# A change to a kernel

A Trainium2 kernel in raw Bass. Each change is traced through the code before it is run; then its result is given, and at the end why.

## The inputs

From the reference program:

~~~python
D_MODEL = 1024
BATCH = 1
SEQ = 512
DEPTH = 1
CHUNK = 64
Q_BLOCK = 128
EPS = 1e-6
H_A = 4
DH_A = 64
W_A = H_A * 2 * DH_A
H_B = 8
DH_B = 64
W_B = H_B * DH_B
H_I = 4
D_I = 64
TOPK_MAX = 256
N_MEM = 256
H_X = 4
DH_X = D_MODEL // H_X
N_GROUPS = 4
EXP_PER_GROUP = 8
N_EXPERTS = N_GROUPS * EXP_PER_GROUP
TOP_K_INNER = 2
D_EXPERT = 512
MOE_BLOCK = 256
IN_WIDTHS = (H_A * 2 * DH_A, H_A * 2 * DH_A, H_A * 2 * DH_A, H_B * DH_B, DH_B, DH_B, H_I * D_I, D_I, H_I)
D_IN = sum(IN_WIDTHS)
IN_SPLITS = tuple(sum(IN_WIDTHS[:i + 1]) for i in range(len(IN_WIDTHS) - 1))
kernel_name = "hybrid_diff_dsa_hiermoe_block"
_drawn_inputs = setup_inputs
def setup_inputs(seed: int = 0) -> dict:
    key = jax.random.key(seed)
    ks = jax.random.split(key, 32)
    def nrm(k, shape, scale):
        return jax.random.normal(k, shape, jnp.float32) * scale
    def gain(k, shape):
        return 1.0 + 0.02 * jax.random.normal(k, shape, jnp.float32)
    L, D = DEPTH, D_MODEL
    return {
        "x": nrm(ks[0], (BATCH, SEQ, D), 1.0),
        "mem": nrm(ks[1], (BATCH, N_MEM, D), 1.0),
        "mix_norm": gain(ks[2], (L, D)),
        "w_in": nrm(ks[3], (L, D, D_IN), D ** -0.5),
        "lam_q1": nrm(ks[4], (L, DH_A), 0.1),
        "lam_k1": nrm(ks[5], (L, DH_A), 0.1),
        "lam_q2": nrm(ks[6], (L, DH_A), 0.1),
        "lam_k2": nrm(ks[7], (L, DH_A), 0.1),
        "diff_subln": gain(ks[8], (L, 2 * DH_A)),
        "w_branch_a": nrm(ks[9], (L, W_A, D), W_A ** -0.5),
        "w_branch_b": nrm(ks[10], (L, W_B, D), W_B ** -0.5),
        "w_gate": nrm(ks[11], (L, D, 2 * D), D ** -0.5),
        "b_gate": nrm(ks[12], (L, 2 * D), 0.02),
        "w_out": nrm(ks[13], (L, D, D), D ** -0.5),
        "cross_norm": gain(ks[14], (L, D)),
        "mem_norm": gain(ks[15], (L, D)),
        "w_cq": nrm(ks[16], (L, D, D), D ** -0.5),
        "w_ckv": nrm(ks[17], (L, D, 2 * D), D ** -0.5),
        "w_co": nrm(ks[18], (L, D, D), D ** -0.5),
        "ffn_norm": gain(ks[19], (L, D)),
        "w_group": nrm(ks[20], (L, D, N_GROUPS), D ** -0.5),
        "b_group": nrm(ks[21], (L, N_GROUPS), 0.01),
        "w_router": nrm(ks[22], (L, D, N_EXPERTS), D ** -0.5),
        "b_router": nrm(ks[23], (L, N_EXPERTS), 0.01),
        "w1": nrm(ks[24], (L, N_EXPERTS, D, D_EXPERT), D ** -0.5),
        "w3": nrm(ks[25], (L, N_EXPERTS, D, D_EXPERT), D ** -0.5),
        "w2": nrm(ks[26], (L, N_EXPERTS, D_EXPERT, D), D_EXPERT ** -0.5),
        "final_norm": gain(ks[27], (D,)),
    }
def setup_inputs(seed=0):
    import zlib
    import numpy as np
    out = dict(_drawn_inputs(seed))
    spreads = {}
    factors = {'lam_q2': 2.759,
     'b_gate': 4.429,
     'cross_norm': 6.169,
     'mem_norm': 8.0,
     'b_group': 56.736,
     'b_router': 33.808,
     'final_norm': 9.706,
     'ffn_norm': 8.0}
    for name, (base, spread) in spreads.items():
        noise = np.random.default_rng([zlib.crc32(name.encode()), seed]).standard_normal(out[name].shape)
        drawn = base * np.exp(spread * noise) if base else spread * noise
        out[name] = __import__('jax').numpy.asarray(drawn.astype(out[name].dtype))
    for name, factor in factors.items():
        out[name] = (out[name] * factor).astype(out[name].dtype)
    return out
~~~

## The kernel

This version passes the check below. Parts that the changes do not touch are left out, as marked.

~~~python
import collections
import math
import concourse.bass as bass
from concourse import mybir
EPS = 1e-6
D = 1024
SEQ = 512
P = 128
KT = D // P
TT = SEQ // P
CHUNK = 64
H_A, DH_A = 4, 64
H_B, DH_B = 8, 64
# ... lines 14 to 16 left out
MT = N_MEM // P
H_X = 4
DH_X = D // H_X
# ... lines 20 to 36 left out
def build(nc, x, mem, mix_norm, w_in, lam_q1, lam_k1, lam_q2, lam_k2, diff_subln, w_branch_a, w_branch_b,
# ... lines 38 to 65 left out
    eraw = [at(f"eraw{s}", [P, 2 * WCH], f32, a) for s, a in enumerate(E_SLOTS)]
# ... lines 67 to 72 left out
    xf = at("xf", [P, TT, D], f32, R_A, 16 * KB)
    gates = at("gates", [P, 2 * KT, SEQ], f32, R_B)
    junk_raw = at("junk_raw", [P, D], f32, R_RAW, 44 * KB)
    junk_c = at("junk_c", [P, D], f32, R_C, 36 * KB)
    hn = at("hn", [P, TT, D], f32, R_B)
    qc_hi, qc_lo = (at(f"qc_{n}", [P, 2, 2, SEQ], f32r, R_B, 8 * KB * i) for i, n in enumerate(("hi", "lo")))
# ... lines 79 to 92 left out
    mrow = at("mrow", [P, MT, D], f32, R_C)
# ... lines 94 to 97 left out
    vc_hi = at("vc_hi", [P, MT, D], f32r, R_C, 32 * KB)
    vc_lo = at("vc_lo", [P, MT, D], f32r, R_RAW, 24 * KB)
    oT_hi = at("oT_hi", [P, KT, SEQ], f32r, R_C, 16 * KB)
    fT = at("fT", [P, KT, SEQ], f32, R_C, 16 * KB)
    gain_o = at("gain_o", [P, D], f32, R_C, 4 * KB)
# ... lines 103 to 112 left out
    xrow = at("xrow", [P, TT, D], f32, R_H)
    ya = at("ya", [P, TT, 512], f32, R_H)
    h = at("h", [P, TT, D], f32, R_H)
    blk = at("blk", [P, D], f32, R_C, 16 * KB)
# ... lines 117 to 121 left out
    Yh = at("Yh", [P, D], f32r, R_C)
    Yl = at("Yl", [P, D], f32r, R_C, 32 * KB)
    S = at("S", [P, SEQ], f32r, R_C, 39 * KB)
    h_hi = at("h_hi", [P, TT, D], f32r, E_SLOTS[7])
    h_lo = at("h_lo", [P, TT, D], f32r, E_SLOTS[8])
    o_rows = at("o_rows", [P, TT, D], f32, E_SLOTS[6])
# ... lines 128 to 135 left out
    junk_t = at("junk_t", [P, D], f32, R_C, 8 * KB)
# ... lines 137 to 141 left out
    Yo = at("Yo", [BLK, D], f32, R_C, 28 * KB)
# ... lines 143 to 149 left out
    slot_i, low_i = (at(n, [P, TOPK * TT], i32, R_C, 23 * KB + 32 * i) for i, n in enumerate(("slot_i", "low_i")))
    low_f, pair_f = (at(n, [P, TOPK * TT], f32, R_C, 23 * KB + 64 + 32 * i) for i, n in enumerate(("low_f", "pair_f")))
# ... lines 152 to 185 left out
    ss = small("ss", [P, 16])
    rs = small("rs", [P, 16])
    nw = small("nw", [P, 16])
    vv = small("vv", [P, 16])
    sqr = small("sqr", [P, 16])
# ... lines 191 to 237 left out
    xrows = nc.dram_tensor("xrows", (SEQ, D), f32).ap()
    ps = [nc.alloc_psum_tensor(f"ps{b}", [P, 512], f32) for b in range(8)]
# ... lines 240 to 252 left out
        for half in (0, 1):
# ... lines 254 to 272 left out
    CH_CV = [tm_chunks(wckv, D + 512 * n) for n in (0, 1)]
# ... lines 274 to 280 left out
    for n, (_, parts) in enumerate(chunks):
# ... lines 282 to 404 left out
    steps += [("norm", "h2"), ("rank",), ("x_at",)]
    use, fills = {}, [0]
    def fill(*key):
        use[key] = (fills[0] % 8, fills[0] // 8)
# ... lines 409 to 438 left out
    bank_uses = [max([n + 1 for b, n in use.values() if b == bank] or [0]) for bank in range(8)]
    sem = nc.alloc_semaphore
# ... lines 441 to 451 left out
    n_sum, n_mean, n_root, n_out = (sem(n) for n in ("norm_sum", "norm_mean", "norm_root", "norm_out"))
# ... lines 453 to 459 left out
    onehots, route_in, route_exp = sem("onehots"), sem("route_in"), sem("route_exp")
    slots_done = sem("slots_done")
    dve_chain, act_chain, pool_chain = sem("dve_chain"), sem("act_chain"), sem("pool_chain")
    blk_loaded, xt_done, xt_kept, e_wused = sem("blk_loaded"), sem("xt_done"), sem("xt_kept"), sem("e_wused")
    sg_done, gg_done, h_done, turned, ht_kept = sem("sg_done"), sem("gg_done"), sem("h_done"), sem("turned"), sem("ht_kept")
    y_half, yh_kept, yl_kept, s_done = sem("y_half"), sem("yh_kept"), sem("yl_kept"), sem("s_done")
    comb_made, comb_added = sem("comb_made"), sem("comb_added")
    over_loaded, over_pe, over_act, over_dve = (sem(f"over_{n}") for n in ("loaded", "pe", "act", "dve"))
    xf_pooled = sem('xf_pooled')
    xf_stored, x_tab, x_found = sem("xf_stored"), sem("x_tab"), sem("x_found")
    diag_made, rows_made, gate_tab, gates_found = sem("diag_made"), sem("rows_made"), sem("gate_tab"), sem("gates_found")
    rows_spread = sem("rows_spread")
    cleared = sem("cleared")
    over_seen, over_clear, over_tab, over_chain = sem("over_seen"), sem("over_clear"), sem("over_tab"), sem("over_chain")
    over_found, over_x, over_link = sem("over_found"), sem("over_x"), sem("over_link")
    over_read = sem("over_read")
    last_loaded = [sem(f"last_loaded{i}") for i in (0, 1)]
    odd_spread, pairs_known, x_halves, x_firsts = (sem(n) for n in ("odd_spread", "pairs_known", "x_halves", "x_firsts"))
    u_half, gain_halved, out_done = (sem(n) for n in ("u_half", "gain_halved", "out_done"))
    out_scaled = [sem(f"out_scaled{t}") for t in range(TT)]
# ... lines 480 to 486 stand in the diff
        NORM_NO[name] = roots[0] + 1
        roots[0] += {"x": TT // 2, "h2": TT, "out": TT // 2}.get(name, 1)
        NORMS[name] = tiles
        OUT_UPTO[name] = sum(NORMS.values())
        SUM_UPTO[name] = sum(n for a, n in NORMS.items() if a != "ya")
    T_NO = {}
    for s in steps:
        if s[0] in ("xT", "yT", "mT", "cT") or s[0] == "av" and UNITS[s[1]][0] == "B":
            T_NO[s] = len(T_NO) + 1
    def kv(qt):
        return P * (qt + 1)
    halves = [s[1] for s in steps if s[0] == "tm" and s[3] == 0]
    def used_when(n):
        if n in halves:
            return half_used, halves.index(n) + 1
        if n - 1 in halves:
            key = ("tm", n - 1, (MT if n - 1 in CH_CV else TT) - 1)
        elif n == CH_VBWI:
            key = ("vbwi",)
        elif n == CH_K:
# ... lines 507 to 521 left out
    W_AT = {ec: n for n, ec in enumerate(SEQ_W)}
# ... lines 523 to 527 left out
    LOADS, PLACE, LAST_OF = [], {}, {}
    dmas, took = collections.Counter(), [0]
    def take(units, pieces=(None,)):
        slot, half = took[0] // 2 % NS, took[0] % 2
# ... lines 532 to 536 left out
        for i, ec in enumerate(units):
# ... lines 538 to 553 left out
    REFILL = next(n for n, load in enumerate(LOADS) if load[-1])
# ... lines 555 to 564 left out
    LANE_BANK = [7, 3]
    LANE_AT = 8
# ... lines 567 to 581 left out
    def row_tile(kk):
        return slice(kk, D, 8)
# ... lines 584 to 588 left out
        slot, half, _, _ = PLACE[e, c]
        return eraw[slot][:, WCH * half + 512 * k:WCH * half + 512 * k + 512]
    def place_view(slot, start, c, n):
        return eraw[slot][:, start:start + WCH * n].rearrange("p (k n) -> p k n", n=512 if c < 4 else D)
    block = nc.Block()
    with block:
        @block.sync
        def _(sp):
# ... lines 597 to 602 left out
            for i, v in enumerate((lam_q1, lam_k1, lam_q2, lam_k2)):
# ... lines 604 to 624 left out
            for s in steps:
                if s == ("norm", "h2"):
# ... lines 627 to 629 left out
                    sp.dma_start(gain_o[:, :], final_norm.partition_broadcast(P)).then_inc(gain_loaded, 16)
# ... lines 631 to 675 left out
            with sp.If(n_over > 0):
# ... lines 677 to 683 left out
                sp.wait_ge(lane_stored, 16)
                for t in range(TT):
                    sp.wait_ge(out_again, t + 1)
# ... lines 687 to 689 left out
            sp.wait_ge(lane_stored, 16)
        @block.gpsimd
        def _(pool):
            links = [0]
            def link(ins):
                links[0] += 1
                ins.then_inc(pool_chain, 1)
                pool.wait_ge(pool_chain, links[0])
# ... lines 698 to 725 left out
            pool.dma_start(xrows[P:2 * P, :], xf[:, 1, :]).then_inc(xf_pooled, 16)
            def take_pair(p):
                pool.memset(blk[:, :], 0.0).then_inc(cleared, 1)
                pool.wait_ge(cleared, p + 1)
                if p == 0:
                    pool.wait_ge(xf_stored, 16 * (TT - 1))
                    pool.wait_ge(xf_pooled, 16)
                    pool.wait_ge(x_found, 1)
                pool.indirect_dma_start(out=blk[:, :], out_offset=None, in_=xrows,
                                        in_offset=bass.IndirectOffsetOnAxis(ap=x_at[:, p:p + 1], axis=0),
                                        bounds_check=SEQ - 1, oob_is_err=False).then_inc(blk_loaded, 16)
                if p == 0:
                    pool.memset(mark[:, :], 0.0).then_inc(gather_begun, 1)
            pool.wait_ge(onehots, 1)
            take_pair(0)
            pool.wait_ge(xt_done, 1)
            take_pair(1)
            for p in range(2, NPAIR):
                pool.wait_ge(xt_done, p)
                take_pair(p)
# ... lines 746 to 752 stand in the diff
            with pool.If(n_over > 0):
                pool.wait_ge(lane_stored, 16)
                with pool.Fori(NE, n_over + NE) as i:
                    pool.wait_ge(over_found, i - (NE - 1))
                    pool.sem_inc(over_seen, 1)
                    pool.memset(blk[0:BLK, :], 0.0).then_inc(over_clear, 1)
                    pool.wait_ge(over_clear, i - (NE - 1))
                    pool.sem_inc(over_seen, 1)
                    pool.indirect_dma_start(out=blk[0:BLK, :], out_offset=None, in_=xrows,
                                            in_offset=bass.IndirectOffsetOnAxis(ap=cur_i[:, 0:1], axis=0),
                                            bounds_check=SEQ - 1, oob_is_err=False).then_inc(over_x, 16)
        @block.scalar
        def _(act):
            def tile_of(*key):
                b, n = use[key]
                act.wait_ge(bank_full[b], n + 1)
                return ps[b]
            def freed(*key):
                return bank_free[use[key][0]]
            def copied(*key):
                b, n = use[key]
                act.wait_ge(bank_free[b], n + 1)
            def root(name, c, step=0):
                act.wait_ge(n_mean, NORM_NO[name] + step)
                act.activation(sqr[:, c], vv[:, c], ACT.Sqrt).then_inc(n_root, 1)
            def norm(name):
# ... lines 779 to 781 left out
                if name == "x":
                    act.wait_ge(const_done, 1)
                    act.activation(sqr[:, 15:16], ident[:, 0:1], ACT.Sqrt)
                first = SUM_UPTO[name] - NORMS[name]
                for t in range(NORMS[name]):
                    if first + t:
                        act.wait_ge(n_sum, first + t)
                    if name == "x":
                        act.wait_ge(x_loaded[t], 16)
                    act.activation(junk_raw[:, :], src[:, t, :], ACT.Square, accum_out=ss[:, t:t + 1]).then_inc(n_sum, 1)
# ... lines 792 to 800 left out
            for s in steps:
                kind = s[0]
                if kind == "cols":
# ... lines 804 to 806 left out
                    act.activation(cols[:, 40:41], p[:, 40:41], ACT.Copy, scale=1.0 - LAMBDA_INIT).then_inc(freed(*s), 1)
# ... lines 808 to 810 left out
                elif kind == "norm":
                    if s[1] != "h2":
                        norm(s[1])
                elif kind == "co":
                    t = s[1]
                    if t == 0:
                        act.activation(sqr[:, 15:16], ident[:, 0:1], ACT.Sqrt)
                        act.wait_ge(const_done, 2)
                        act.activation(odd_b[:, :, :], odd_e[:, :].unsqueeze(1).to_broadcast([P, TT, NE]), ACT.Copy,
                                       scale=0.5 / P).then_inc(odd_spread, 1)
                    act.wait_ge(n_sum, SUM_UPTO["h1"] + t)
                    copied("tm", CH_CO[1], t)
                    act.activation(junk_c[:, :], h[:, t, :], ACT.Square, accum_out=ss[:, t:t + 1]).then_inc(n_sum, 1)
                elif kind == "hv":
                    t = s[1]
                    act.wait_ge(n_mean, NORM_NO["h2"] + t)
                    act.activation(sqr[:, t:t + 1], vv[:, t:t + 1], ACT.Sqrt).then_inc(n_root, 1)
# ... lines 828 to 830 left out
                elif kind == "hx":
                    t = s[1]
                    act.wait_ge(h2_rooted, t + 1)
                    act.activation(xf[:, t, :], h[:, t, :], ACT.Copy, scale=rs[:, t:t + 1]).then_inc(n_out, 1)
                    if t != 1:
                        store_row(t)
                elif kind == "h1sum":
                    t = s[1]
                    act.wait_ge(n_sum, SUM_UPTO["h1"] - TT + t)
                    for n in CH_WO:
                        copied("tm", n, t)
                    act.activation(junk_raw[:, :], h[:, t, :], ACT.Square, accum_out=ss[:, t:t + 1]).then_inc(n_sum, 1)
# ... lines 843 to 851 left out
                elif kind in ("xT", "mT", "cT"):
# ... lines 853 to 858 left out
                    act.activation(dst[:, k, :], p[:, 0:ncol], ACT.Copy,
                                   scale=cols[:, g0 + k:g0 + k + 1]).then_inc(act_hi, 1)
                elif kind == "yT":
                    j = s[2]
                    act.activation(yaT_hi[:, j, :], tile_of(*s)[:, :], ACT.Copy, scale=cols[:, 40:41]).then_inc(act_hi, 1)
# ... lines 864 to 867 left out
                elif kind == "fm":
# ... lines 869 to 879 left out
                    elif n in CH_QA:
                        act.activation(qaT[:, 2 * CH_QA.index(n) + j, :], p[:, :], ACT.Copy,
                                       scale=DH_A ** -0.5).then_inc(freed(*s), 1)
                    elif n in CH_KA:
                        act.activation(kaT[:, 2 * CH_KA.index(n) + j, :], p[:, :], ACT.Copy).then_inc(freed(*s), 1)
                    elif n in CH_QB:
                        act.activation(qbT[:, 2 * CH_QB.index(n) + j, :], p[:, :], ACT.Copy,
                                       scale=DH_B ** -0.5).then_inc(freed(*s), 1)
# ... lines 888 to 893 left out
                    elif n in CH_CQ:
# ... lines 895 to 897 left out
                        act.activation(qc_hi[:, hx % 2, j, :], p[:, :], ACT.Copy, scale=DH_X ** -0.5).then_inc(qc_high, 1)
                elif kind == "vbwi":
                    act.activation(vbwi[:, :], tile_of(*s)[0:DH_B + H_I, :], ACT.Copy).then_inc(freed(*s), 1)
                elif kind == "vbwiT":
                    p = tile_of(*s)[:, 0:TT * 68].rearrange("p (t n) -> p t n", n=68)
                    act.activation(wi[:, :, :], p[:, :, 64:68], ACT.Copy, scale=H_I ** -0.5 * D_I ** -0.5)
# ... lines 904 to 928 left out
                elif kind == "fin" and UNITS[s[1]][0] == "B":
# ... lines 930 to 932 left out
                    for m in (0, 1):
                        b = sbuf[u % 3][m][:, 0:kv(qt)]
                        ins = act.activation(b, b, ACT.Copy, scale=rsum[:, u % 3, m:m + 1])
# ... lines 936 to 945 left out
                elif kind == "av":
                    u = s[1]
                    br, qt, j = UNITS[u]
                    if br == "A":
                        p = tile_of(*s)
                        act.activation(p[:, P:2 * P], p[:, 0:P], ACT.Square, scale=rsum[:, u % 3, 0:1],
                                       accum_out=ss[:, H_A * qt + j:H_A * qt + j + 1])
                        act.activation(ya[:, qt, P * j:P * j + P], tile_of(*s)[:, 0:P], ACT.Copy,
                                       scale=rsum[:, u % 3, 0:1]).then_inc(freed(*s), 1)
# ... lines 955 to 992 left out
            act.activation(by_p[:, :, :], one_pair[:, :, :], ACT.Copy, scale=p_col[:, 0:1])
            for t in range(TT):
                ins = act.activation(by_tile[:, t::TT, :], one_pair[:, t::TT, :], ACT.Copy, scale=float(P * t - NONE_AT))
# ... lines 996 to 998 left out
            def rows_kept(p):
# ... lines 1000 to 1006 left out
                for k in range(4):
                    ins = act.activation(XT[p % 2][:, k, :], ps[0][:, P * k:P * k + P], ACT.Copy, scale=gain_x[:, k:k + 1])
# ... lines 1009 to 1017 left out
            def last_hidden(half):
                p = NPAIR - 1
                act.wait_ge(turned, p + half + 1)
                act.wait_ge(e_wused, both_used(p - 1, 5))
                act.activation(HT[:, 2 * half:2 * half + 2, :],
                               ps[U_BANK[half]][:, 0:2 * P].rearrange("p (f n) -> p f n", n=P),
                               ACT.Copy).then_inc(ht_kept, 1)
# ... lines 1025 to 1034 left out
            act.activation(gain_o[:, :], gain_o[:, :], ACT.Copy, scale=-0.5).then_inc(gain_halved, 1)
            for p in range(NPAIR):
# ... lines 1037 to 1044 left out
                if 0 < p < NPAIR - 1:
                    output(p - 1)
                if p == 0:
                    act.wait_ge(slots_done, 1)
                if p + 1 < NPAIR:
                    rows_kept(p + 1)
                if p == 0:
                    for k, bank in enumerate((3, 6)):
                        act.wait_ge(rows_made, k + 1)
                        act.activation(slot_row[:, k, :], ps[bank][:, :], ACT.Copy).then_inc(rows_spread, 1)
            n_over = act.value_load(over_i[0:1, 0:1], min_val=0, max_val=MAX_OVER)
            def high_rows(n):
                c = slice(512 * n, 512 * n + 512)
                act.activation(h_hi[:, :, c], h[:, :, c], ACT.Copy).then_inc(h_high, 1)
            def squares(t):
                act.wait_ge(n_sum, SUM_UPTO["h2"] + t)
                act.activation(o_rows[:, TT - 1, :], h[:, t, :], ACT.Square, accum_out=ss[:, t:t + 1]).then_inc(n_sum, 1)
            act.activation(sqr[:, 15:16], ident[:, 0:1], ACT.Sqrt)
            act.wait_ge(comb_added, NC * (NPAIR - 1))
            act.wait_ge(e_wused, both_used(NPAIR - 2, 5))
# ... lines 1065 to 1075 stand in the diff
            for n, bank in enumerate(LANE_BANK):
                act.wait_ge(lane_made, n + 1)
                act.activation(junk_t[:, 512 * n:512 * n + 512], ps[bank][:, :], ACT.Square,
# ... lines 1079 to 1084 stand in the diff
                    for k in range(KT):
                        ins = act.activation(XTo[:, k, :], ps[7 * (k // 4)][:, BLK * (k % 4):BLK * (k % 4) + BLK],
                                             ACT.Copy, scale=gain_x[:, k:k + 1])
                    ins.then_inc(over_act, 1)
                    act.wait_ge(over_pe, i * 5 - (NE * 5 - 3))
                    act.activation(Gs_o[0:BLK, :], ps[1][0:BLK, :], ACT.Copy)
                    act.activation(Us_o[0:BLK, :], ps[2][0:BLK, :], ACT.Copy).then_inc(over_act, 1)
                    act.wait_ge(over_pe, i * 5 - (NE * 5 - 4))
                    act.activation(sg_o[:, :, :], ps[3][:, 0:4 * BLK].rearrange("p (f n) -> p f n", n=BLK),
                                   ACT.Sigmoid).then_inc(over_act, 1)
                    act.wait_ge(over_pe, i * 5 - (NE * 5 - 5))
                    for n in (0, 1):
                        ins = act.activation(Yo[:, 512 * n:512 * n + 512], ps[4 + n][0:BLK, :], ACT.Copy, scale=cur_f[:, 1:2])
                    ins.then_inc(over_act, 1)
                act.activation(sqr[:, 15:16], ident[:, 0:1], ACT.Sqrt)
                for t in range(TT):
                    act.wait_ge(comb_added, NC * (NPAIR - 1) + LAST_COMB.index((t, 1)) + 1)
                    act.wait_ge(n_sum, SUM_UPTO["h2"] + TT + t)
                    act.activation(junk_t[:, :], h[:, t, :], ACT.Square, accum_out=ss[:, t:t + 1]).then_inc(n_sum, 1)
                    if t >= 2:
                        root("out", slice(2 * t - 4, 2 * t - 2), t)
        @block.vector
        def _(dve):
            links = [0]
            def link(ins):
                links[0] += 1
                ins.then_inc(dve_chain, 1)
                dve.wait_ge(dve_chain, links[0])
# ... lines 1113 to 1121 left out
            def inverse_root(name, n, c, step=0):
                v, r, w = vv[:, c], rs[:, c], nw[:, c]
                if name != "x" and step == 0:
                    dve.wait_ge(n_out, OUT_UPTO[name] - NORMS[name])
                dve.tensor_scalar(v, ss[:, c], 1.0 / n, EPS, ALU.mult, ALU.add).then_inc(n_mean, 1)
                dve.wait_ge(n_root, NORM_NO[name] + step)
                link(dve.reciprocal(r, sqr[:, c]))
# ... lines 1129 to 1132 left out
            def norm(name):
                if name == "x":
                    for step in (0, 1):
                        dve.wait_ge(n_sum, 2 * step + 2)
                        inverse_root(name, D, slice(2 * step, 2 * step + 2), step)
                        for t in (2 * step, 2 * step + 1):
                            dve.tensor_scalar(xrow[:, t, :], xrow[:, t, :], rs[:, t:t + 1], None, ALU.mult).then_inc(n_out, 1)
                    return
                dve.wait_ge(n_sum, SUM_UPTO[name])
                inverse_root(name, D, slice(0, NORMS[name]))
                for t in range(NORMS[name]):
                    r = rs[:, t:t + 1]
                    dve.tensor_scalar(mrow[:, t, :], mrow[:, t, :], r, None, ALU.mult).then_inc(n_out, 1)
            def norm_of_tile(name, t):
                dve.wait_ge(n_sum, SUM_UPTO[name] - TT + t + 1)
                inverse_root(name, D, slice(t, t + 1), t)
                dve.scalar_tensor_tensor(h[:, t, :], h[:, t, :], rs[:, t:t + 1], gain_o[:, :],
                                         ALU.mult, ALU.mult).then_inc(n_out, 1)
            for s in steps:
                kind = s[0]
                if kind == "norm" and s[1] != "h2":
# ... lines 1154 to 1164 left out
                elif kind == "h1root":
                    dve.wait_ge(n_sum, SUM_UPTO["h1"])
                    inverse_root("h1", D, slice(0, TT))
                elif kind == "h1scale":
                    t = s[1]
                    dve.tensor_scalar(hn[:, t, :], h[:, t, :], rs[:, t:t + 1], None, ALU.mult).then_inc(n_out, 1)
# ... lines 1171 to 1224 left out
                elif kind == "fin":
# ... lines 1226 to 1230 left out
                    if br == "A":
                        link(dve.reciprocal(rsum[:, u % 3, 0:2], ssum[:, u % 3, 0:2]))
# ... lines 1233 to 1236 left out
                    else:
                        dve.reciprocal(rsum[:, u % 3, 0:2], ssum[:, u % 3, 0:2]).then_inc(sum_inverted, 1)
# ... lines 1239 to 1246 left out
                elif kind == "yanorm":
# ... lines 1248 to 1250 left out
                    dve.tensor_tensor(y, y, rs[:, 0:16].unsqueeze(2).to_broadcast([P, 16, P]), ALU.mult).then_inc(n_out, 1)
# ... lines 1252 to 1282 left out
                elif kind == "hv":
# ... lines 1284 to 1286 left out
                    dve.wait_ge(n_sum, SUM_UPTO["h2"] - TT + t + 1)
                    dve.tensor_scalar(vv[:, t:t + 1], ss[:, t:t + 1], 1.0 / D, EPS, ALU.mult, ALU.add).then_inc(n_mean, 1)
# ... lines 1289 to 1291 left out
                elif kind == "hc":
                    t = s[1]
                    r, w = rs[:, t:t + 1], nw[:, t:t + 1]
                    dve.wait_ge(n_mean, NORM_NO["h2"] + t)
                    dve.wait_ge(n_root, NORM_NO["h2"] + t)
                    link(dve.reciprocal(r, sqr[:, t:t + 1]))
                    link(dve.tensor_tensor(w, r, r, ALU.mult))
                    link(dve.tensor_tensor(w, w, vv[:, t:t + 1], ALU.mult))
# ... lines 1300 to 1341 left out
                elif kind == "cfin":
# ... lines 1343 to 1345 left out
                    link(dve.reciprocal(rsum[:, hx % 2, 0:TT], ssum[:, hx % 2, 0:TT]))
# ... lines 1347 to 1356 left out
            for half, ts in enumerate((range(TT - 1), [TT - 1])):
                p = tile_of("logits", half)
                for t in ts:
                    ins = dve.scalar_tensor_tensor(r_log[:, t, :], p[:, (NG + NE) * t:(NG + NE) * (t + 1)], rs[:, t:t + 1],
# ... lines 1361 to 1416 left out
            link(dve.reciprocal(g12[:, 0, :], r_gsum))
# ... lines 1418 to 1476 left out
                for n in (0, 1):
                    dve.wait_ge(yh_kept, 2 * p + n + 1)
                    c = slice(512 * n, 512 * n + 512)
                    dve.tensor_tensor(Yl[:, c], ps[4 + n][:, :], Yh[:, c].bitcast(f32), ALU.subtract).then_inc(yl_kept, 1)
            def add_one(no, t, n, bank):
                dve.wait_ge(comb_made, no + 1)
                if no >= NC:
                    dve.wait_ge(comb_added, no + 1 - NC // 2)
                v = h[:, t, 512 * n:512 * n + 512]
                dve.tensor_tensor(v, ps[bank][:, :], v, ALU.add).then_inc(comb_added, 1)
            def add_half(p, half):
                for j in range(NC // 2 * half, NC // 2 * (half + 1)):
                    add_one(NC * p + j, *COMB[j], comb_bank(p, j))
            def lane_tokens():
                link(dve.tensor_copy(lane_tok[:, :], x_at[:, NPAIR - 1:NPAIR]))
                dve.tensor_scalar(lane_diag[:, :], ident[:, :], lane_tok[:, 0:1], None, ALU.mult).then_inc(lane_spread, 1)
                link(dve.tensor_scalar(tok_at[:, :], tile_col[:, 0:TT], p_col[:, 0:1], float(NONE_AT), ALU.add, ALU.add))
            def lane_tables():
                dve.wait_ge(lane_row, 1)
                tokens = ps[LANE_BANK[0]][:, 0:P]
# ... lines 1497 to 1502 stand in the diff
                dve.tensor_tensor(h_lo[:, :, c], h[:, :, c], h_hi[:, :, c].bitcast(f32), ALU.subtract).then_inc(h_low, 1)
            def body(p):
                if p == NPAIR - 1:
                    dve.wait_ge(e_wused, both_used(p - 1, 3))
                    lane_tokens()
                    rest(p - 1)
                    add_half(p - 1, 0)
                dve.wait_ge(sg_done, p + 1)
                dve.tensor_tensor(gg[:, :], ps[1][:, :], sg[:, :], ALU.mult).then_inc(gg_done, 1)
                if 0 < p < NPAIR - 1:
                    rest(p - 1)
                if p + 1 < NPAIR:
                    rows_kept(p + 1)
                if 0 < p < NPAIR - 1:
                    add_half(p - 1, 0)
                if p and p != NPAIR - 2:
                    add_half(p - 1, 1)
                if p == NPAIR - 1:
                    lane_tables()
                dve.wait_ge(gg_done, p + 1)
                if p:
                    dve.wait_ge(turned, p)
                else:
                    dve.wait_ge(rows_made, TOPK)
                if p < NPAIR - 1:
                    dve.wait_ge(e_wused, both_used(p, 3))
# ... lines 1529 to 1540 stand in the diff
                if p == NPAIR - 2:
                    add_half(p - 1, 1)
                if p < NPAIR - 1:
                    owned(p)
            rows_kept(0)
            rest_of_tables()
            dve.wait_ge(gates_found, 1)
            dve.tensor_copy(pair_gates[:, :], ps[GATE_BANK][:, 0:NE // 2])
            link(dve.tensor_copy(lane_col[:, :], ps[GATE_BANK][:, NE // 2:NE // 2 + 1]))
            link(dve.tensor_scalar(pair_slots[:, :], pairs[:, 0:NE // 2], lane_col[:, 0:1], None, ALU.add))
            for p in range(NPAIR):
# ... lines 1552 to 1598 stand in the diff
                def far_link(ins):
                    far_links[0] += 1
                    ins.then_inc(over_chain, 1)
                    dve.wait_ge(over_chain, far_links[0])
                dve.wait_ge(comb_added, NC * (NPAIR - 1))
                far_link(dve.memset(count_o[:, :], -1.0))
                far_link(dve.tensor_scalar(c_o[:, :], lane_col[0:BLK, :], float(BLK * NE - BLK), None, ALU.add))
                wide = [P, TOPK * TT, NOQ]
                far_link(dve.tensor_copy(slot_i[:, :], slot_f[:, :]))
                far_link(dve.tensor_scalar(low_i[:, :], slot_i[:, :], 2 * BLK - 1, None, ALU.bitwise_and))
                far_link(dve.tensor_copy(low_f[:, :], low_i[:, :]))
                far_link(dve.tensor_tensor(pair_f[:, :], slot_f[:, :], low_f[:, :], ALU.subtract))
                far_link(dve.tensor_tensor(far_pair[:, :, :], pairs[:, NE // 2:].unsqueeze(1).to_broadcast(wide),
                                           pair_f[:, :].unsqueeze(2).to_broadcast(wide), ALU.is_equal))
                pair_hots(far_pair, [(far_p, None), (far_tile, tile_col)] + list(zip(far_gate, gate_part)))
                lane_hots(lane_o, lane, low_f).then_inc(over_tab, 1)
                dve.wait_ge(over_tab, 2)
                dve.tensor_scalar(tab_o[:, 0, :], ps[0][0:BLK, 0:2 * NOQ], float(NONE_AT), None, ALU.add)
                far_link(dve.tensor_copy(tab_o[:, 1, :], ps[0][0:BLK, 2 * NOQ:4 * NOQ]))
                with dve.Fori(NE, n_over + NE) as i:
# ... lines 1619 to 1638 left out
                    for (t, n), bank in zip(LAST_COMB, LAST_BANK):
                        v = h[:, t, 512 * n:512 * n + 512]
                        ins = dve.tensor_tensor(v, ps[bank][:, :], v, ALU.add)
# ... lines 1642 to 1645 left out
                for step in (0, 1):
                    mean(step, TT)
                    dve.wait_ge(n_mean, NORM_NO["out"] + 2 + step)
                    dve.wait_ge(n_root, NORM_NO["out"] + 2 + step)
                    r, w, v, q = (a[:, 2 * step:2 * step + 2] for a in (rs, nw, vv, sqr))
                    far_link(dve.reciprocal(r, q))
# ... lines 1652 to 1654 left out
                    for t in (2 * step, 2 * step + 1):
                        dve.scalar_tensor_tensor(h[:, t, :], h[:, t, :], rs[:, t:t + 1], gain_o[:, :],
                                                 ALU.mult, ALU.mult).then_inc(out_again, 1)
        @block.tensor
        def _(pe):
# ... lines 1660 to 1682 left out
            def stay_awake(n):
                for _ in range(n):
                    pe.matmul(ps[IDLE_BANK][:, 0:256], ident[:, :], gain_o[:, 0:256], start=True, stop=True)
            for s in steps:
# ... lines 1687 to 1776 left out
                elif kind == "tm":
# ... lines 1778 to 1788 left out
                    tiles = MT if what[:2] == "vc" else TT
                    passes = [(range(tiles), range(4))]
                    if what == "co0":
                        passes = [(range(tiles), (0, 1)), (range(tiles), (2, 3))] if half else [(range(tiles - 1), range(4))]
# ... lines 1793 to 1967 left out
            def transpose_rows(p):
# ... lines 1969 to 1971 left out
                for k in range(KT):
                    ins = pe.transpose(ps[7 * (k // 4)][:, P * (k % 4):P * (k % 4) + P], blk[:, row_tile(k)], ident[:, :])
# ... lines 1974 to 1976 left out
            def loaded(p, c):
                for e in (2 * p, 2 * p + 1):
                    if (e, c) == SPARED:
                        pe.wait_ge(spare_loaded, 64)
                    else:
                        slot, _, first, upto = PLACE[e, c]
                        pe.wait_ge(e_loaded[slot][first], upto)
# ... lines 1984 to 2035 left out
                for n, f in [(0, 0), (1, 0), (0, 1), (1, 1)] if c == 4 or last else [(0, 0), (0, 1), (1, 0), (1, 1)]:
                    ff = 2 * (c - 4) + f
                    if last and n == 0:
                        pe.wait_ge(last_loaded[f], 32)
                    for m in (0, 1):
                        rows = slice(BLK * m, BLK * m + BLK)
                        ins = pe.matmul(ps[4 + n][rows, :], HT[:, ff, rows], unit_rows(2 * p + m, c, 2 * f + n),
                                        start=(ff == 0), stop=(ff == 3))
                        if (n, ff, m) == (0, 3, 1):
                            ins.then_inc(y_half, 1)
                        if (n, f) == (1, 1):
                            ins.then_inc(e_wused, 1)
            def combine(t, n, bank):
                o = ps[bank][:, :]
                c = slice(512 * n, 512 * n + 512)
                pe.matmul(o, S[:, P * t:P * t + P], Yh[:, c], start=True, stop=False)
                pe.matmul(o, S[:, P * t:P * t + P], Yl[:, c], start=False, stop=True).then_inc(comb_made, 1)
            def combine_half(p, half):
                pe.wait_ge(s_done, 2 * p + 2)
                pe.wait_ge(yl_kept, 2 * p + 2)
                for j in range(NC // 2 * half, NC // 2 * (half + 1)):
# ... lines 2057 to 2067 stand in the diff
                if p == NPAIR - 1:
                    pe.wait_ge(xt_kept, 2 * p + 1)
                    turn_hidden(p - 1)
                    down(p - 1, 4)
                    down(p - 1, 5)
                    pe.wait_ge(comb_added, NC * (p - 1))
                    up(p, 0)
                    combine_half(p - 1, 0)
                    up(p, 1)
                    pe.wait_ge(lane_spread, 1)
                    pe.matmul(ps[LANE_BANK[0]][:, 0:P], ones_f[:, :], lane_diag[:, :], start=True, stop=True).then_inc(lane_row, 1)
                    combine_half(p - 1, 1)
                    last_up(2)
                    last_up(3)
                    turn_last(0)
                    own_rows(0)
                    turn_last(1)
                    return
                if p:
                    pe.wait_ge(xt_kept, 2 * p + 1)
# ... lines 2088 to 2094 left out
                else:
# ... lines 2096 to 2102 left out
                    for k, bank in enumerate((3, 6)):
                        pe.wait_ge(diag_made, k + 1)
                        pe.matmul(ps[bank][:, :], ones_f[:, :], diag[k][:, :, :], start=True, stop=True).then_inc(rows_made, 1)
# ... lines 2106 to 2111 left out
                if p == NPAIR - 2:
                    pe.wait_ge(gg_done, p + 1)
                    up(p, 3)
                    combine_half(p - 1, 1)
                    return
                up(p, 3, (0, 1))
                combine_half(p - 1, 1)
                up(p, 3, (2, 3))
            for b in range(8):
                if bank_uses[b] and b != use["x_at",][0]:
                    pe.wait_ge(bank_free[b], bank_uses[b])
            pe.wait_ge(x_found, 1)
            pe.wait_ge(gate_tab, 1)
            o = ps[GATE_BANK]
            pair_table(o[:, 0:NE // 2], one_lane, slice(0, P), by_gate)
            pe.matmul(o[:, NE // 2:NE // 2 + 1], lane[:, :], ident[:, 0:1], start=True, stop=True).then_inc(gates_found, 1)
            stay_awake(2)
            transpose_rows(0)
            for p in range(NPAIR):
                body(p)
# ... lines 2132 to 2145 stand in the diff
                    for half in (0, 1):
                        c = NOQ * (2 * k + half)
                        ins = pair_table(ps[0][0:BLK, c:c + NOQ], lane_o, slice(BLK * half, BLK * half + BLK), v)
                ins.then_inc(over_tab, 1)
                with pe.Fori(NE, n_over + NE) as i:
                    pe.wait_ge(over_loaded, i * 96 - (NE * 96 - 96))
                    pe.wait_ge(over_x, i * 16 - (NE * 16 - 16))
                    for k in range(KT):
                        ins = pe.matmul(ps[7 * (k // 4)][:, BLK * (k % 4):BLK * (k % 4) + BLK], blk[0:BLK, row_tile(k)],
                                        ident[0:BLK, 0:BLK], start=True, stop=True)
                    ins.then_inc(over_pe, 1)
                    pe.wait_ge(over_act, i * 4 - (NE * 4 - 1))
                    for m in (0, 1):
                        for k in range(KT):
                            ins = pe.matmul(ps[1 + m][0:BLK, :], XTo[:, k, :], eraw[m][:, 512 * k:512 * k + 512],
                                            start=(k == 0), stop=(k == KT - 1))
                    ins.then_inc(over_pe, 1)
                    pe.wait_ge(over_act, i * 4 - (NE * 4 - 2))
                    for src, bank in ((Gs_o, 3), (Us_o, 6)):
                        for f in range(4):
                            ins = pe.matmul(ps[bank][:, BLK * f:BLK * f + BLK], src[0:BLK, hidden_tile(f)],
# ... lines 2167 to 2169 left out
                    for ff in range(4):
                        for n in (0, 1):
                            ins = pe.matmul(ps[4 + n][0:BLK, :], HTo[:, ff, :],
                                            eraw[2][:, D * ff + 512 * n:D * ff + 512 * n + 512],
# ... lines 2174 to 2177 left out
                    for (t, n), bank in zip(LAST_COMB, LAST_BANK):
                        ins = pe.matmul(ps[bank][:, :], S_o[:, P * t:P * t + P], Yo[:, 512 * n:512 * n + 512],
# ... lines 2180 to 2185 left out
                for j, (t, n) in enumerate(LAST_COMB):
# ... lines 2187 to 2191 left out
def kernel(**inputs):
# ... lines 2193 to 2201 left out
    out = nc.dram_tensor("out", (1, SEQ, D), mybir.dt.float32, kind="ExternalOutput").ap()
    build(nc, out=out, **args)
    return run_bass_kernel_spmd(nc, [arrays], core_ids=[0]).results[0]["out"]
~~~

## The check

Each version is built for the chip and then run in the instruction-level simulator with its race detector on. The run must end, and the outputs must be finite and agree with the reference within bounds. A version can fail by a data race, a semaphore race, a deadlock, NaN or inf, wrong values, a read of memory that it has not written, or a refusal by the build. The simulator fills memory that was never written with NaN and refuses most reads of bytes that still belong to an earlier tile.

## Change 1, to the kernel above

~~~diff
--- before.py
+++ after.py
@@ -480,7 +480,7 @@
     h_high, h_low = sem("h_high"), sem("h_low")
     lane_spread, lane_row, lanes_known = sem("lane_spread"), sem("lane_row"), sem("lanes_known")
     lane_made, lane_sum, lane_mean, lane_root = (sem(f"lane_{n}") for n in ("made", "sum", "mean", "root"))
-    lane_scaled, lane_stored, out_again = sem("lane_scaled"), sem("lane_stored"), sem("out_again")
+    lane_rooted, lane_scaled, lane_stored, out_again = (sem(n) for n in ("lane_rooted", "lane_scaled", "lane_stored", "out_again"))
     NORMS, SUM_UPTO, OUT_UPTO, NORM_NO = {}, {}, {}, {}
     roots = [0]
     for name, tiles in (("x", TT), ("ya", 1), ("mem", MT), ("h1", TT), ("h2", TT), ("out", TT)):
@@ -746,7 +746,7 @@
             pool.wait_ge(slots_done, 1)
             n_over = pool.value_load(over_i[0:1, 0:1], min_val=0, max_val=MAX_OVER)
             pool.wait_ge(out_done, 16 * TT)
-            pool.wait_ge(lane_scaled, 1)
+            pool.wait_ge(lane_scaled, 2)
             pool.indirect_dma_start(out=out[0], out_offset=bass.IndirectOffsetOnAxis(ap=x_at[:, NPAIR - 1:NPAIR], axis=0),
                                     in_=blk[:, :], in_offset=None,
                                     bounds_check=SEQ - 1, oob_is_err=False).then_inc(lane_stored, 16)
@@ -1065,11 +1065,11 @@
             high_rows(0)
             squares(0)
             squares(1)
-            last_hidden(0)
-            last_hidden(1)
             root("out", slice(0, 2), 0)
             high_rows(1)
+            last_hidden(0)
             squares(2)
+            last_hidden(1)
             squares(3)
             root("out", slice(2, 4), 1)
             output(NPAIR - 1)
@@ -1079,6 +1079,8 @@
                                accum_out=ss[:, LANE_AT + n:LANE_AT + n + 1]).then_inc(lane_sum, 1)
             act.wait_ge(lane_mean, 1)
             act.activation(sqr[:, LANE_AT:LANE_AT + 1], vv[:, LANE_AT:LANE_AT + 1], ACT.Sqrt).then_inc(lane_root, 1)
+            act.wait_ge(lane_rooted, 1)
+            act.activation(blk[:, 0:512], blk[:, 0:512], ACT.Copy, scale=rs[:, LANE_AT:LANE_AT + 1]).then_inc(lane_scaled, 1)
             with act.If(n_over > 0):
                 with act.Fori(NE, n_over + NE) as i:
                     act.wait_ge(over_pe, i * 5 - (NE * 5 - 2))
@@ -1497,6 +1499,19 @@
                 for t in range(TT):
                     dve.tensor_scalar(St[:, t, :], tokens, tok_at[:, t:t + 1], None, ALU.is_equal)
                 dve.tensor_scalar(twin[:, :], tokens, lane_tok[:, 0:1], None, ALU.is_equal).then_inc(lanes_known, 1)
+            def mean(step, first=0):
+                c = slice(2 * step, 2 * step + 2)
+                dve.wait_ge(n_sum, SUM_UPTO["h2"] + first + 2 * step + 2)
+                dve.tensor_scalar(vv[:, c], ss[:, c], 1.0 / D, EPS, ALU.mult, ALU.add).then_inc(n_mean, 1)
+            def minus_two_roots(step):
+                c = slice(2 * step, 2 * step + 2)
+                r, w = rs[:, c], nw[:, c]
+                dve.wait_ge(n_mean, NORM_NO["out"] + step)
+                dve.wait_ge(n_root, NORM_NO["out"] + step)
+                link(dve.reciprocal(r, sqr[:, c]))
+                link(dve.tensor_tensor(w, r, r, ALU.mult))
+                link(dve.tensor_tensor(w, w, vv[:, c], ALU.mult))
+                link(dve.scalar_tensor_tensor(r, w, -3.0, r, ALU.add, ALU.mult))
             def low_rows(n):
                 dve.wait_ge(h_high, n + 1)
                 c = slice(512 * n, 512 * n + 512)
@@ -1529,12 +1544,14 @@
                     dve.scalar_tensor_tensor(Hs[:, :], gg[:, :], pair_gates[:, p:p + 1], ps[2][:, :],
                                              ALU.mult, ALU.mult).then_inc(h_done, 1)
                 else:
+                    low_rows(0)
                     for half, bank in enumerate(U_BANK):
                         c = slice(DE // 2 * half, DE // 2 * half + DE // 2)
                         if half == 0:
                             dve.wait_ge(u_half, 1)
                         else:
-                            low_rows(0)
+                            mean(0)
+                            minus_two_roots(0)
                             dve.wait_ge(e_wused, both_used(p, 3))
                         dve.scalar_tensor_tensor(Hs[:, c], gg[:, c], pair_gates[:, p:p + 1], ps[bank][:, 0:DE // 2],
                                                  ALU.mult, ALU.mult).then_inc(h_done, 1)
@@ -1552,47 +1569,38 @@
                 if p == NPAIR - 1:
                     n_over = dve.value_load(over_i[0:1, 0:1], min_val=0, max_val=MAX_OVER)
                 body(p)
-            def mean(step, first=0):
-                c = slice(2 * step, 2 * step + 2)
-                dve.wait_ge(n_sum, SUM_UPTO["h2"] + first + 2 * step + 2)
-                dve.tensor_scalar(vv[:, c], ss[:, c], 1.0 / D, EPS, ALU.mult, ALU.add).then_inc(n_mean, 1)
-            def roots_of(c):
-                r, w = rs[:, c], nw[:, c]
-                link(dve.reciprocal(r, sqr[:, c]))
-                link(dve.tensor_tensor(w, r, r, ALU.mult))
-                link(dve.tensor_tensor(w, w, vv[:, c], ALU.mult))
-                link(dve.scalar_tensor_tensor(r, w, -3.0, r, ALU.add, ALU.mult))
-            def minus_two_roots(step, first=0):
-                dve.wait_ge(n_mean, NORM_NO["out"] + first + step)
-                dve.wait_ge(n_root, NORM_NO["out"] + first + step)
-                roots_of(slice(2 * step, 2 * step + 2))
             def scaled(t):
                 dve.scalar_tensor_tensor(o_rows[:, t, :], h[:, t, :], rs[:, t:t + 1], gain_o[:, :],
                                          ALU.mult, ALU.mult).then_inc(out_scaled[t], 1)
-            mean(0)
             dve.wait_ge(gain_halved, 1)
-            minus_two_roots(0)
             scaled(0)
             scaled(1)
             low_rows(1)
             mean(1)
             minus_two_roots(1)
             scaled(2)
+            scaled(3)
             rest(NPAIR - 1)
-            scaled(3)
+            def gained(n):
+                half = slice(512 * n, 512 * n + 512)
+                dve.tensor_tensor(blk[:, half], ps[LANE_BANK[n]][:, :], gain_o[:, half], ALU.mult)
             c = slice(LANE_AT, LANE_AT + 1)
             dve.wait_ge(lane_sum, 1)
             link(dve.tensor_scalar(vv[:, c], ss[:, c], 1.0 / D, EPS, ALU.mult, ALU.add))
+            gained(0)
             dve.wait_ge(lane_sum, 2)
             dve.scalar_tensor_tensor(vv[:, c], ss[:, LANE_AT + 1:LANE_AT + 2], 1.0 / D, vv[:, c],
                                      ALU.mult, ALU.add).then_inc(lane_mean, 1)
+            gained(1)
             dve.wait_ge(lane_mean, 1)
             dve.wait_ge(lane_root, 1)
-            roots_of(c)
-            for n, bank in enumerate(LANE_BANK):
-                half = slice(512 * n, 512 * n + 512)
-                ins = dve.scalar_tensor_tensor(blk[:, half], ps[bank][:, :], rs[:, c], gain_o[:, half], ALU.mult, ALU.mult)
-            ins.then_inc(lane_scaled, 1)
+            r, w = rs[:, c], nw[:, c]
+            link(dve.reciprocal(r, sqr[:, c]))
+            link(dve.tensor_tensor(w, r, r, ALU.mult))
+            link(dve.tensor_tensor(w, w, vv[:, c], ALU.mult))
+            dve.scalar_tensor_tensor(r, w, -3.0, r, ALU.add, ALU.mult).then_inc(lane_rooted, 1)
+            dve.wait_ge(lane_rooted, 1)
+            dve.tensor_scalar(blk[:, 512:1024], blk[:, 512:1024], rs[:, c], None, ALU.mult).then_inc(lane_scaled, 1)
             with dve.If(n_over > 0):
                 owned(NPAIR - 1)
                 far_links = [0]
@@ -2057,11 +2065,11 @@
                     if half and comb_bank(p, j) == COMB_BANK[j]:
                         pe.wait_ge(comb_added, NC * p + j - NC // 2 + 1)
                     combine(*COMB[j], comb_bank(p, j))
-            def own_rows(n):
+            def own_rows(n, tiles=range(TT)):
                 c = slice(512 * n, 512 * n + 512)
                 pe.wait_ge(lanes_known, 1)
                 pe.wait_ge(h_low, n + 1)
-                for t in range(TT):
+                for t in tiles:
                     for part in (h_hi, h_lo):
                         pe.matmul(ps[LANE_BANK[n]][:, :], St[:, t, :], part[:, t, c], start=(t == 0 and part is h_hi), stop=False)
             def body(p):
@@ -2132,14 +2140,14 @@
             n_over = pe.value_load(over_i[0:1, 0:1], min_val=0, max_val=MAX_OVER)
             down(NPAIR - 1, 4)
             down(NPAIR - 1, 5)
-            own_rows(1)
             for n, bank in enumerate(LANE_BANK):
+                own_rows(1, (2 * n, 2 * n + 1))
                 pe.wait_ge(yl_kept, 2 * (NPAIR - 1) + n + 1)
                 c = slice(512 * n, 512 * n + 512)
                 pe.matmul(ps[bank][:, :], twin[:, :], Yh[:, c], start=False, stop=False)
                 pe.matmul(ps[bank][:, :], twin[:, :], Yl[:, c], start=False, stop=True).then_inc(lane_made, 1)
             with pe.If(n_over > 0):
-                pe.wait_ge(lane_scaled, 1)
+                pe.wait_ge(lane_scaled, 2)
                 pe.sem_inc(over_pe, 1)
                 pe.wait_ge(over_tab, 1)
                 for k, v in enumerate(((far_p, far_tile), far_gate)):
~~~

### Trace

1. Hunks in order.
   - `lane_rooted` is a new semaphore.
   - Pool waits `lane_scaled` at 2.
   - ScalarE moves `last_hidden(0)` and `last_hidden(1)` behind root 0 and `high_rows(1)`.
   - ScalarE scales `blk[:, 0:512]` after `lane_rooted`.
   - `mean` and `minus_two_roots` are defined earlier, and `roots_of` goes.
   - `low_rows(0)` moves before the `u_half` wait, and the first two roots of "out" move between the halves of `Hs`.
   - The VectorE tail gets `gained(0)`, `gained(1)`, `scaled(3)` before `rest`, and a closing scale of `blk[:, 512:1024]`.
   - `own_rows` takes a tile range.
   - PE interleaves it with the twin matmuls on banks 7 and 3, and waits `lane_scaled` at 2.

2. Could the new order deadlock in the last body?
   - ScalarE passes `comb_added >= NC * (NPAIR - 1)`. VectorE meets it with `add_half(p - 1, 0)` and `add_half(p - 1, 1)`, both before the else branch.
   - The `e_wused` wait is met by PE's `down(p - 1, 5)`, which precedes `up(p, 0)`.
   - ScalarE then runs `high_rows(0)` (h_high = 1) and squares 0 and 1 (n_sum = base + 2). It stops in root 0 for `n_mean` at `NORM_NO["out"]`.
   - VectorE runs `low_rows(0)` on h_high 1, waits `u_half`, writes the first half of `Hs`, and runs `mean(0)` on base + 2, which frees root 0. `n_root` then frees `minus_two_roots(0)`.
   - None of the printed waits on that path needs `last_hidden`. The bodies of `last_up` and `turn_last` are left out; the printed order places both `last_up` calls before `turn_last(0)`.

3. Does PE still advance?
   - `turn_last(0)` should need the first `Hs` half, written before `mean(0)`.
   - `own_rows(0)` needs `lanes_known` and `h_low` 1. `low_rows(0)` now gives h_low earlier than before.
   - `turn_last(1)` needs the second half, issued after root 0 and the `e_wused` wait at `both_used(p, 3)`, which belongs to the earlier `last_up` work.
   - ScalarE reaches `last_hidden(0)` after `high_rows(1)`, which waits for nothing. `last_hidden(1)` needs turned p + 2. By then `squares(2)` needs only base + 2.
   - PE's two `down` calls consume `HT`, VectorE supplies `mean(1)` after `low_rows(1)`, and root 1 and `output` follow. The ring does not close.

4. Was the `u_half` wait protecting the bytes of `h_lo`?
   - `h_lo` fills `E_SLOTS[8]`, which may have held expert weights. The new `low_rows(0)` no longer follows `u_half` of the last pair.
   - A remaining guard is `dve.wait_ge(h_high, n + 1)`. ScalarE increments it only after `act.wait_ge(e_wused, both_used(NPAIR - 2, 5))`, so every chunk of pair NPAIR - 2 has been consumed.
   - Could the last pair have weights in slot 8? The body of `take` and the value of NS are left out. A pair has twelve chunks of two halves per slot, so six slots. If NS is 9, pair 15 starts at 90 mod 9 = 0 and takes slots 0 to 5, leaving 6, 7 and 8 for `o_rows`, `h_hi` and `h_lo`.
   - The printed `h_hi` write in slot 7 and the squares scratch in slot 6 rely on that same wait. The special loads of the last pair are unseen, so some doubt stays here.

5. Are the statistics overwritten too soon?
   - `mean(0)` writes `vv[:, 0:2]` from `ss[:, 0:2]` after base + 2, so squares 0 and 1 have landed.
   - Squares 2 and 3 write `ss` columns 2 and 3, disjoint. Root 0 reads `vv` after `n_mean` and VectorE reads `sqr` after `n_root`.
   - Between root steps the counts rise by one each, from one engine apiece, so no foreign increment meets the waits.
   - In the overflow block, `mean(step, TT)` still finds its definition; the shown code there spells out its own reciprocal. No printed call to `roots_of` remains.

6. `scaled(3)` before `rest`: ScalarE uses `o_rows[:, TT - 1, :]` as scratch for all squares. `mean(1)` waits base + 4, so the last square is complete before `scaled(3)` writes there. `rest` still receives `yh_kept` from `output(NPAIR - 1)`, which depends on nothing after `mean(1)` in VectorE's printed order.

7. PE accumulation in two pieces.
   - Trip n = 0: tiles 0 and 1 into bank 3, with start at t = 0 on `h_hi`; then twin matmuls into bank 7, the last with stop and lane_made 1.
   - Trip n = 1: tiles 2 and 3 into bank 3 with start false, then the twins, lane_made 2.
   - The Trainium skill's PSUM page says a starting matmul clears written bits of its own 2 KiB bank only. Bank 7's open group, started in the earlier `own_rows(0)`, therefore keeps its bits. Each bank sums eight row products and two twins, as before.

8. Bank collisions on the lane banks.
   - ScalarE squares bank 7 after lane_made 1 and gives lane_sum 1. `gained(0)` reads bank 7 only after `wait_ge(lane_sum, 1)`, while PE writes bank 3 or ScalarE reads bank 3.
   - `gained(1)` reads bank 3 after lane_sum 2. PE rewrites neither until lane_scaled 2, and the VectorE increment in that count stands behind both reads.

9. Who touches `blk` before `gained(0)`? Its last gather was read by PE's transposes, earlier in PE order than lane_made 1; lane_sum 1 carries that forward. `junk_t` spans 8 to 12 KiB of R_C and `blk` 16 to 20 KiB, so they are apart. `gain_o` is complete from `gain_halved`.

10. Does ScalarE read half 0 too early, or VectorE half 1?
    - The Trainium skill's VectorE page warns that consecutive operations do not make a read after write safe without a wait.
    - After `gained(1)` come three links, each with an increment and wait on `dve_chain`, then `lane_rooted` and its wait. VectorE is a strict FIFO, and a later completion waited on stands past `gained(1)`.
    - ScalarE's `lane_rooted` wait covers `gained(0)` and `rs` column 8. The two final scales touch columns 0:512 and 512:1024.

11. Is `lane_scaled` ambiguous with two producers? Each adds 1 and the printed waits ask for 2, the full total. Pool's store and PE's overflow entry therefore need both. After the store, Pool's memset of `blk` waits `lane_stored`.

12. Values and legality. The root step gives r(w - 3), about -2/sqrt, and `gain_o` holds -0.5 gain. Multiplying by the gain first and the root second gives the same product within rounding. `gained` has one PSUM input and one SBUF input; both scales take a [P, 1] SBUF operand.

13. Weighing: steps 2 and 3 close the cycle question, 7 to 11 close the lane work. The riskiest access is the earlier `h_lo` write, held by `h_high` behind the `e_wused` wait. The riskiest new pair is the split scale of `blk`, held by `lane_rooted` and the count of 2. A pass is forecast.

Verdict before the run: it passes the check (chance of passing: 88 in 100).

### Result

The version passed the check. It also gave the right result on a Trainium2 chip.

## Why change 1 passed

A near version failed with a data race:

~~~text
PsumBankConflict: PSUM bank conflict (core 0): Activation READ(ps7) and the earlier DVE READ(ps7) both use PSUM bank 7, partitions 0-31, and nothing orders them: the earlier instruction is DVE instruction #902 and engine Activation is only synchronized with DVE instructions through #900.
Prior Instruction I-4317 : DVE TensorTensor wait:S[lane_made]>=1 out=[dt.float32@blk_113_set:[[1024, 128], [1, 512]]] in=[dt.float32@ps7_set:[[512, 128], [1, 512]], dt.float32@gain_o_101_set:[[1024, 128], [1, 512]]] op=AluOpType.mult 
[cut]
~~~

From that version to this one:

~~~diff
--- before.py
+++ after.py
@@ -1584,14 +1584,13 @@
             def gained(n):
                 half = slice(512 * n, 512 * n + 512)
-                dve.wait_ge(lane_made, n + 1)
                 dve.tensor_tensor(blk[:, half], ps[LANE_BANK[n]][:, :], gain_o[:, half], ALU.mult)
             c = slice(LANE_AT, LANE_AT + 1)
-            gained(0)
             dve.wait_ge(lane_sum, 1)
             link(dve.tensor_scalar(vv[:, c], ss[:, c], 1.0 / D, EPS, ALU.mult, ALU.add))
-            gained(1)
+            gained(0)
             dve.wait_ge(lane_sum, 2)
             dve.scalar_tensor_tensor(vv[:, c], ss[:, LANE_AT + 1:LANE_AT + 2], 1.0 / D, vv[:, c],
                                      ALU.mult, ALU.add).then_inc(lane_mean, 1)
+            gained(1)
             dve.wait_ge(lane_mean, 1)
             dve.wait_ge(lane_root, 1)
~~~

The place most open to breakage is the lane tail, where ScalarE squares PSUM banks 7 and 3 for its sums and VectorE now reads the same banks early in `gained`. PE's `lane_made` releases ScalarE's square. In the near version `gained(0)` waited on that same count, so nothing ordered the two reads. The message names `DVE TensorTensor wait:S[lane_made]>=1` reading `ps7` and an `Activation READ(ps7)`, likely the Square, with ScalarE synchronized only through DVE #900 while the read is #902.

Here `gained(0)` follows `dve.wait_ge(lane_sum, 1)`, which the bank 7 Square raises on completion. `gained(1)` follows `dve.wait_ge(lane_sum, 2)`, raised by the bank 3 Square. While VectorE reads bank 7, ScalarE can be only in bank 3. The kernel before the change read both banks only after `lane_root`, behind both squares.

The deciding rule is in the message and the Trainium skill's PSUM page: two engines may not access one bank and quadrant at once, two reads included, and the page measured wrong data on trn2. The halves of `blk` then meet only behind `lane_rooted`, and Pool's store waits for `lane_scaled` at 2.

The trace in hindsight. The forecast was right. Step 8 decided it: "`gained(0)` reads bank 7 only after `wait_ge(lane_sum, 1)`" is the order the near version lacked. Recounted: bank 7 and bank 3 each take eight row products and two twins, three links follow `gained(1)`, and `mean(1)` waits for base + 4. Step 4 rested on a guess for NS and on the left-out `take`, and step 3 on the left-out `last_up` and `turn_last`. The pass settles both doubts for the checked input, and the right result on the chip agrees. Step 13 ranked the `h_lo` write and the split scale above the bank reads, where the near version broke.

To carry over. When a VectorE read of a PSUM bank is moved ahead of its old wait, check that it is still ordered against the other engine's read of that bank and quadrant, and not only behind the matmul that filled it.
